# A change to a kernel

A Trainium2 kernel in raw Bass. Each change is traced through the code before it is run; then its result is given, and at the end why.

## The inputs

From the reference program:

~~~python
D_MODEL = 1024
BATCH = 1
SEQ = 512
DEPTH = 1
HEAD_DIM = 64
ATTN_WIDTH = D_MODEL // 2
N_ATTN_HEADS = ATTN_WIDTH // HEAD_DIM
N_KV_HEADS = 2
KV_WIDTH = N_KV_HEADS * HEAD_DIM
WINDOW = 128
BLOCK = 128
ROPE_THETA = 500000.0
ROTARY_DIM = HEAD_DIM // 4
POOL_WINDOWS = (2, 4, 8, 16)
N_POOL_GROUPS = len(POOL_WINDOWS)
POOL_WIDTH = D_MODEL // 2
POOL_GROUP_WIDTH = POOL_WIDTH // N_POOL_GROUPS
MIX_WIDTH = ATTN_WIDTH + POOL_WIDTH
IN_WIDTH = ATTN_WIDTH + 2 * KV_WIDTH + POOL_WIDTH
D_FF = 2816
EPS = 1e-6
DEPTH_2 = 2
CHUNK = 64
ROPE_THETA_2 = 10000.0
A_Q_HEADS = (D_MODEL // 2) // HEAD_DIM
A_KV_HEADS = A_Q_HEADS // 4
A_WINDOW = 128
A_PREV_CHUNKS = A_WINDOW // CHUNK
B_KEY_DIM = 128
B_VAL_DIM = 128
B_HEADS = (D_MODEL // 2) // B_VAL_DIM
B_BLOCK = 32
C_HEADS = D_MODEL // HEAD_DIM
C_PREV_CHUNKS = 8
REL_CLIP = 128
CONV_WIDTH = 3
A_Q_DIM = A_Q_HEADS * HEAD_DIM
A_KV_DIM = A_KV_HEADS * HEAD_DIM
B_QK_DIM = B_HEADS * B_KEY_DIM
B_V_DIM = B_HEADS * B_VAL_DIM
def setup_inputs(seed=0):
    out = dict(first_inputs(seed))
    for name, value in second_inputs(seed + 1).items():
        if name != "x":
            out[name + "_2"] = value
    return out
def setup_inputs(seed=0):
    import zlib
    import numpy as np
    out = dict(_drawn_inputs(seed))
    spreads = {}
    factors = {'sink_logits': 64.0, 'even_sinks_2': 64.0, 'hgrn_norm_w_2': 7.749, 'ffn_conv_b_2': 3.335}
    for name, (base, spread) in spreads.items():
        noise = np.random.default_rng([zlib.crc32(name.encode()), seed]).standard_normal(out[name].shape)
        drawn = base * np.exp(spread * noise) if base else spread * noise
        out[name] = jnp.asarray(drawn.astype(out[name].dtype))
    for name, factor in factors.items():
        out[name] = (out[name] * factor).astype(out[name].dtype)
    return out
~~~

## The kernel

This version passes the check below. Parts that the changes do not touch are left out, as marked.

~~~python
import concourse.bass as bass
import numpy as np
from concourse import mybir
from contextlib import ExitStack
F32 = mybir.dt.float32
F32R = mybir.dt.float32r
U32 = mybir.dt.uint32
U16 = mybir.dt.uint16
ALU = mybir.AluOpType
ACT = mybir.ActivationFunctionType
P = 128
T = 512
D = 1024
KD = D // P
F = 2816
KF = F // P
# ... lines 17 to 21 left out
HALF = T // 2
# ... lines 23 to 31 left out
SEVEN = ("up1", "up2", "up3", "up4")
PLAIN = 6
QUAD = KD // 2 * P
# ... lines 35 to 48 left out
    def __init__(self, name, kind, pairs, groups, evac, first=0, lead=0):
        self.name, self.kind, self.pairs, self.groups, self.evac = name, kind, pairs, groups, evac
# ... lines 51 to 69 left out
    _s.q0, _s.g0, _s.p0 = _q, _g, _p
# ... lines 71 to 76 left out
BY = {s.name: s for s in STAGES}
# ... lines 78 to 117 left out
def repeat(eng, n, body, first=0, last=0):
# ... lines 119 to 130 left out
def build(nc, x_t, vecs, weights, mixer_consts, pool_tab, small_consts, pool_w, sinks, rel_bias, out_t, scratch, skew, stop=None):
# ... lines 132 to 134 left out
    with ExitStack() as ctx:
        base = nc.sbuf_base
        place = [(base + 31) // 32 * 32]
        ROOM = T * 4
        def at(name, shape, dt, offset):
            return nc.alloc_sbuf_tensor_at(name, shape, dt, offset=offset)
# ... lines 141 to 144 left out
        def sem(name):
            return ctx.enter_context(nc.semaphore(name))
        act_at = place[0]
# ... lines 148 to 158 left out
        prod = new("prod", T)
# ... lines 160 to 173 left out
        proj = at("proj", [P, 24 * T], F32, act_at)
        mconst = at("mconst", [P, 2 * T + 384], F32, act_at + 24 * ROOM)
        swapped = at("swapped", [P, T], F32, act_at + 27 * ROOM)
# ... lines 177 to 180 left out
        squares = at("squares", [P, KD * T], F32, act_at)
        squares0 = at("squares0", [P, KD * T], F32, act_at + 32 * ROOM)
        squares1 = at("squares1", [P, KD * T], F32, act_at + 16 * ROOM)
# ... lines 184 to 189 stand in the diff
        xq32 = at("xq32", [P, 14 * XQ], F32, act_at + 32 * ROOM)
        open_hi = at("open_hi", [P, PAIR], F32R, x_at + 8 * ROOM)
        open_lo = at("open_lo", [P, PAIR], F32R, x_at + 12 * ROOM)
        y = at("y", [P, KD * T], F32, x_at)
        up_at = lambda n, words, k: at(n, [P, words], F32, act_at + k * ROOM)
        pool_at = act_at + 14 * ROOM
        pw = at("pw", [P, 4 * P], F32, pool_at)
        ptab = at("ptab", [P, 4 * TAIL], F32, pool_at + ROOM)
        csum = at("csum", [P, T + 1 + 2 * PAD], F32, pool_at + 6 * ROOM)
        pool_e = at("pool_e", [P, T + 1], F32, pool_at + 8 * ROOM)
# ... lines 200 to 209 left out
        s_t, reset, o_norm, o_sq = sq, gated, gate, prod
# ... lines 211 to 215 left out
        mask3 = at("mask3", [P, P], F32, spare_at)
        weigh_words, turned_words = weigh[:, :].bitcast(U16), turned[:, :].bitcast(U16)
        halves = at("halves", [P, 8 * T], U16, halves_at)
        crossed = [at(f"crossed{k}", [P, 4 * T], U16, o) for k, o in enumerate((sq_at, act_at + 26 * ROOM))]
# ... lines 220 to 223 left out
        raw_landed = [sem(f"raw_landed{k}") for k in range(2)]
# ... lines 225 to 257 left out
        ssum_ready = sem("ssum_ready")
# ... lines 259 to 334 left out
        hg_gated = sem("hg_gated")
        xq_sum, xq_hi_ready, xq_ready = sem("xq_sum"), sem("xq_hi_ready"), sem("xq_ready")
        seven_done = sem("seven_done")
        seven_kept = sem("seven_kept")
        w_summed = sem("w_summed")
        w_sum_hi_ready, w_sum_lo_ready = sem("w_sum_hi_ready"), sem("w_sum_lo_ready")
        fourth_ready = sem("fourth_ready")
        third_landed, copy_landed, fifth_landed = sem("third_landed"), sem("copy_landed"), sem("fifth_landed")
        NEG, ROW, INV = (tiny[:, 16 * k:16 * (k + 1)] for k in range(3))
        std4, inv4 = tiny[:, 112:116], tiny[:, 116:120]
        sink_col, neg_sink, decay = tiny[:, 80:96], tiny[:, 96:112], tiny[:, 128:192]
        h_sum, h_std, h_inv = tiny[:, 232:236], tiny[:, 236:240], tiny[:, 244:248]
        lb_m, lb_e, lb_s, lb, lb_rest = (tiny[:, 192 + 8 * k:200 + 8 * k] for k in range(5))
        IN, OUT = ("in1", "in2"), ("out1", "out2")
        def key_bias(n, lo, nk):
            off = (lo - (n - 1)) * P
            return mask[:, off:off + nk * P]
        def pool_gpsimd(eng):
            for g, w in enumerate(POOL_WINDOWS):
# ... lines 354 to 358 left out
                eng.tensor_tensor(pool_e[:, :], csum[:, PAD + half:PAD + half + T + 1], csum[:, PAD - half:PAD - half + T + 1],
                                  ALU.subtract).then_inc(csum_used, 1)
# ... lines 361 to 365 left out
                eng.tensor_tensor(own, gated[:, :], own, ALU.subtract).then_inc(pool_diff, 1)
# ... lines 367 to 446 left out
        def pair_load_act(eng, step):
# ... lines 448 to 452 left out
            eng.dma_start(raw[:, q % 2 * PAIR:(q % 2 + 1) * PAIR], weights[st.name][q - st.q0]).then_inc(raw_landed[q % 2], 16)
        def slot_act(eng, i):
# ... lines 455 to 466 left out
            if s == 0 and 0 <= c < KD:
                eng.wait_ge(w_weighed, NPARTS * (c + 1))
                eng.activation(chunk(mix_hi, c), pair_bank(c), ACT.Copy).then_inc(w_mix_hi, 1)
# ... lines 470 to 477 left out
        def slot_dve(eng, i, link, between=lambda: None):
# ... lines 479 to 515 left out
            if s == 0 and 0 <= c < KD:
                eng.wait_ge(w_mix_hi, c + 1)
                eng.tensor_tensor(chunk(mix_lo, c), pair_bank(c), chunk(mix_hi, c).bitcast(F32), ALU.subtract).then_inc(w_mix, 1)
# ... lines 519 to 627 left out
        def grouped_act(eng, a, i):
            u0 = a * GSTEPS[0]
            u = i - 2
            if 0 <= u < GSTEPS[a]:
# ... lines 632 to 636 left out
                eng.activation(g_turned_at(a, u)[:, :, 0:w], both[:, :, 0:w], ACT.Copy).then_inc(g_copied, 1)
            c = mixed_at(a, i)
            if c is not None:
                eng.wait_ge(g_weighed, u0 + len(GPARTS[a]) * (c + 1))
                eng.activation(chunk(mix_hi, c), pair_bank(c), ACT.Copy).then_inc(mix_hi_ready, 1)
# ... lines 642 to 649 left out
        def grouped_dve(eng, a, i, link):
# ... lines 651 to 675 left out
            if c is not None:
                eng.wait_ge(mix_hi_ready, KD * a + 4 + c + 1)
                eng.tensor_tensor(chunk(mix_lo, c), pair_bank(c), chunk(mix_hi, c).bitcast(F32), ALU.subtract).then_inc(mix_ready, 1)
# ... lines 679 to 694 left out
        def rope_dve(eng, a, j):
# ... lines 696 to 701 left out
            eng.tensor_tensor(prod[:, :], swapped[:, :], sin, ALU.mult).then_inc(g_rope_read, 1)
            eng.wait_ge(g_rope_read, r + 1)
            eng.wait_ge(rope_cos, r + 1)
            eng.tensor_tensor(tile_at(a, j), up[:, :], prod[:, :], ALU.add).then_inc(g_rope_done, 1)
# ... lines 706 to 775 left out
        def hgrn_act(eng, g):
# ... lines 777 to 797 left out
            if 0 <= hd < 4 and e == 7:
                eng.wait_ge(hg_tp, 2 * hd + 1)
                eng.activation(chunk(hf, hd), bank(O_BANK), ACT.Copy).then_inc(hg_tb, 1)
            if 0 <= hd < 4 and e == 13:
                eng.wait_ge(hg_tp, 2 * hd + 2)
                eng.activation(chunk(hv, hd), bank(O_BANK), ACT.Copy).then_inc(hg_ta, 1)
# ... lines 804 to 814 left out
            if 0 <= hd < 4 and e == 15:
                eng.wait_ge(hg_gated, hd + 1)
                eng.activation(chunk(mix_hi, 4 + hd), chunk(hg, hd), ACT.Copy).then_inc(mix_hi_ready, 1)
        def hgrn_begin_dve(eng, link):
# ... lines 819 to 822 left out
            eng.tensor_tensor(lb_m[:, 4:8], lb1, lb_s[:, 0:4], ALU.subtract).then_inc(lb_ready, 1)
# ... lines 824 to 827 left out
        def hgrn_dve(eng, g, link):
# ... lines 829 to 849 left out
            if g == 57:
                eng.wait_ge(hg_cum, 1)
                cum = hc[:, :].rearrange("p (b l) -> p b l", l=HGRN_BLOCK)
                eng.tensor_tensor(hf.rearrange("p (b l) -> p b l", l=HGRN_BLOCK),
                                  cum[:, :, HGRN_BLOCK - 1:HGRN_BLOCK].to_broadcast([P, 4 * NHB, HGRN_BLOCK]), cum,
                                  ALU.subtract).then_inc(hg_diff, 1)
# ... lines 856 to 927 left out
        def tail_product(m, hf):
            return (gate, gated, prod, up)[m % 4] if hf else (gate, gated, prod)[m % 3]
# ... lines 930 to 961 left out
        def quad(t, n, count=1):
            return t[:, n * QUAD:(n + count) * QUAD]
# ... lines 964 to 966 left out
            return slice((7 + n) * XQ, (7 + n + count) * XQ)
        def seven_index(st, f):
            return SEVEN.index(st.name) * (KF - PLAIN) + f - PLAIN
# ... lines 970 to 975 stand in the diff
        def first_piece(t, j):
            w = KD * P // X_LOADS
            return t[:, 0:PAIR].rearrange("p (a k) -> p a k", a=2)[:, :, j * w:(j + 1) * w]
        @block.sync
        def _(sp):
            for st in stages:
                src = weights[st.name]
                def load(i, s, st=st, src=src):
# ... lines 984 to 986 left out
                    if st.kind == "in":
                        n = PAIR
                        a = src[i * 2 + s] if isinstance(i, int) else src[bass.ds(i * 2 + s, 1)].rearrange("a p w -> (a p) w")
                    else:
# ... lines 991 to 993 left out
                        a = src[m] if isinstance(i, int) else src[bass.ds(m, 1)].rearrange("a p w -> (a p) w")
                        a = a[:, c0:c0 + n]
                    if st.q0 == 0 and s == 0 and isinstance(i, int) and i == 0:
                        w = KD * T // X_LOADS
                        for j in range(X_LOADS):
                            done = raw_landed[0] if j == X_LOADS - 1 else first_landed[j]
# ... lines 1000 to 1006 left out
                    sp.dma_start(raw[:, slot * PAIR:slot * PAIR + n], a).then_inc(raw_landed[slot], 16)
# ... lines 1008 to 1054 left out
        def _(pe):
# ... lines 1056 to 1060 left out
            def mean_squares(r):
                pe.wait_ge(small_landed, 16)
                pe.wait_ge(ssum_ready, KD * (r + 1))
# ... lines 1064 to 1076 left out
            def mean_half(hf, st):
                apart = 2 if hf and st.name in OUTS_HALVED else 1
                if hf:
                    pe.wait_ge(ssum_ready, KD * (st.stat + 1) - apart)
                    pe.wait_ge(sq_ready, KD * (st.stat + 1))
                else:
                    if st.name in DOWNS:
                        pe.wait_ge(ssum_ready, KD * st.stat + KD - 1)
# ... lines 1085 to 1087 left out
                for b in (2 * hf, 2 * hf + 1):
                    own = bank(STATS_BANK)[:, b:b + 1]
                    ins = pe.matmul(own, ssum[:, b * P:(b + 1) * P], mean_d[:, 0:1], start=True, stop=False)
                    if b % 2:
                        ins.then_inc(ssum_ready if hf else a_sum, apart)
# ... lines 1093 to 1179 left out
            def first_pair_pe(st):
                before = stages[stages.index(st) - 1]
# ... lines 1182 to 1184 left out
                for hf in range(2):
                    for k in range(KD):
                        if hf == 0 and k == 0 and not gated_pair:
                            pe.wait_ge(lo_rounded, q + 1)
                            pe.wait_ge(evacuated, st.g0 - 1)
                            pe.wait_ge(a_evac, halves_up_to(before))
# ... lines 1191 to 1220 left out
            def values_pe(st):
                before = BY["down3"]
                n0, q = HALVED.index(before.name), st.q0
                for hf in range(2):
                    for kk in range(4):
                        if hf == 0 and kk == 0:
                            pe.wait_ge(lo_rounded, q + 1)
                            pe.wait_ge(evacuated, st.g0 - 1)
                            pe.wait_ge(a_evac, halves_up_to(before))
# ... lines 1230 to 1315 left out
            def seven_pe(st, f):
                n, q = seven_index(st, f), st.q0 + f
                ra, rb, rc = seven_banks(st, f)
# ... lines 1319 to 1342 left out
                pe.wait_ge(w_sum_lo_ready, 3 * n + 1)
                quarter(ra, of_sum(0), 4, False).then_inc(seven_done, 1)
                quarter(rb, of_pair(8), 1, True).then_inc(seven_done, 1)
                pe.wait_ge(seven_kept, 3 * n + 2)
                pe.wait_ge(w_sum_lo_ready, 3 * n + 2)
                quarter(ra, of_sum(1), 5, False).then_inc(seven_done, 1)
                pe.wait_ge(seven_kept, 3 * n + 3)
                pe.wait_ge(w_sum_lo_ready, 3 * n + 3)
                quarter(rb, of_sum(2), 3, False).then_inc(seven_done, 1)
# ... lines 1352 to 1393 left out
            def weave_out_pe(pe, st, a):
                for g in range(1, KD * KD // (2 if a else 1) + 1):
# ... lines 1396 to 1408 left out
                    elif end:
# ... lines 1410 to 1413 left out
            for st in stages:
# ... lines 1415 to 1421 left out
                    split_pe(pe, st)
                elif st.name in OUT:
                    weave_out_pe(pe, st, OUT.index(st.name))
                elif st.kind == "in":
# ... lines 1426 to 1432 stand in the diff
                            slot = (st.q0 + s) % 2
                            opens = isinstance(i, int) and i == 0 and s == 0 and not mixed
                            if opens and halves:
# ... lines 1436 to 1445 left out
                            elif i:
                                pe.wait_ge(evacuated, st.g0)
                            for k in range(KD):
# ... lines 1449 to 1470 left out
                                if s == 1 and isinstance(i, int) and i == 0 and not mixed:
                                    if k == stats_at:
# ... lines 1473 to 1507 left out
        def round_weights(eng, q, i, per):
            slot = q % 2
            wait(eng, raw_landed[slot], 16 * (q // 2 + 1) + 8 * per * i)
# ... lines 1511 to 1513 left out
            eng.activation(w_hi[:, w], raw[:, w], ACT.Copy).then_inc(hi_rounded, 1)
        def round_piece(eng, piece):
            if piece:
                q, p = piece
                if p == 0:
                    eng.wait_ge(raw_landed[q % 2], 16 * (q // 2 + 1))
                    eng.wait_ge(pair_done, q - 1)
                w = piece_of(q, p)
                eng.activation(w_hi[:, w], raw[:, w], ACT.Copy).then_inc(hi_piece, 1)
# ... lines 1523 to 1530 left out
        def rest_weights(eng, q, i, per):
            slot = q % 2
            wait(eng, hi_rounded, whole_rounds(q) + per * i)
            n = PAIR_TILES[q] * P
            w = slice(slot * PAIR, slot * PAIR + n)
            eng.tensor_tensor(w_lo[:, w], raw[:, w], w_hi[:, w].bitcast(F32), ALU.subtract).then_inc(lo_rounded, 1)
        def square(eng, r, m, src, parity):
            wait_act(eng, ssum_ready, KD * r + m - 1)
            eng.activation(chunk(sq, parity), src, ACT.Square).then_inc(sq_ready, 1)
        def add_square(eng, r, m, parity):
            wait(eng, sq_ready, KD * r + m + 1)
            wait(eng, ssum_ready, KD * r + m)
            eng.tensor_tensor(ssum[:, :], ssum[:, :], chunk(sq, parity), ALU.add).then_inc(ssum_ready, 1)
        def square_apart(eng, r, m):
            eng.activation(chunk(squares_at(r), m), chunk(h, m), ACT.Square).then_inc(sq_ready, 1)
        def sum_squares(eng, r, link):
# ... lines 1547 to 1551 left out
            eng.tensor_tensor(ssum[:, :], own[:, 0:T], own[:, T:2 * T], ALU.add).then_inc(ssum_ready, KD)
        def round_x(eng, n, m, col):
            eng.activation(chunk(x_source(n), m), chunk(h, m), ACT.Copy, scale=column(vec, col + m)).then_inc(x_hi_ready, 1)
        def rest_x(eng, n, m, col):
            wait(eng, x_hi_ready, KD * n + m + 1)
            eng.scalar_tensor_tensor(chunk(x_source(n), KD + m), chunk(h, m), column(vec, col + m),
                                     chunk(x_source(n), m).bitcast(F32), ALU.mult, ALU.subtract).then_inc(x_ready, 1)
        @block.scalar
        def _(eng):
# ... lines 1561 to 1563 left out
            def square_half(st, hf, m=KD - 1):
                before = halves_up_to(st) - KD + m
                if hf == 0:
                    eng.wait_ge(a_evac, before + 1)
                    if st.name in DOWNS:
                        eng.wait_ge(ssum_ready, KD * st.stat + m - 1)
                    elif m >= 2:
                        eng.wait_ge(a_sum, before - 1)
                else:
                    eng.wait_ge(evacuated, st.g0 + st.groups - KD + m + 1)
                    eng.wait_ge(ssum_ready, KD * st.stat + m - 1)
                src = half_chunk(h if st.evac == "add" else y, m, hf)
                eng.activation(half_chunk(sq, m % 2, hf), src, ACT.Square).then_inc(sq_ready if hf else a_sq, 1)
# ... lines 1577 to 1591 left out
            def break_out_act(st, bar):
                q = st.q0 + st.pairs
                for m in range(KD):
                    if m < 3:
                        round_piece(eng, (q - 1, m + 1))
                    elif m < 7:
                        if m == 3:
                            eng.wait_ge(raw_landed[q % 2], 16 * (q // 2 + 1))
# ... lines 1600 to 1608 left out
            def next_weights_piece(st, q, p):
                if p == 0:
                    eng.wait_ge(raw_landed[(q + 1) % 2], 16 * ((q + 1) // 2 + 1))
# ... lines 1612 to 1660 left out
            def break_act(st, bar):
                q = st.q0 + st.pairs
                eng.wait_ge(raw_landed[(q - 1) % 2], 16 * ((q - 1) // 2 + 1))
                eng.wait_ge(pair_done, q - 2)
                for part in range(2):
                    eng.activation(last_part(w_hi, q - 1, part), last_part(raw, q - 1, part), ACT.Copy)\
# ... lines 1667 to 1670 left out
                if not ends:
                    eng.wait_ge(raw_landed[q % 2], 16 * (q // 2 + 1))
                    eng.activation(tile_half(w_hi, q, 1), tile_half(raw, q, 1), ACT.Copy).then_inc(tile1_hi, 1)
                square_half(st, 0)
                root_half(st, 0)
                if ends:
                    square_half(st, 1)
                    root_half(st, 1)
                    for m in (1, 3, 5, 7):
                        eng.wait_ge(tail_pe, m // 2 + 1)
                        eng.activation(half_chunk(h, m, 1), tail_bank(st, m)[:, cols(1)], ACT.Copy).then_inc(tail_act, 1)
                    return
                eng.wait_ge(pair_done, q - 1)
                eng.activation(tile_half(w_hi, q, 0), tile_half(raw, q, 0), ACT.Copy).then_inc(hi_rounded, 1)
                (value_chunks_act if st.name == "down3" else chunks_act)(st, bar, q)
            def first_tap(st, f):
                layer = SEVEN.index(st.name) - 2
# ... lines 1688 to 1692 left out
                eng.wait_ge(gate_ready, f0 + 1 + f)
                wait(eng, prod_ready, f0 + f)
                eng.activation(gated[:, :], gate[:, :], ACT.Silu if f0 < 2 * KF else ACT.Gelu).then_inc(gated_ready, 1)
            def round_pair_summed(st, f):
                n, q = seven_index(st, f), st.q0 + f
                if st.evac == "conv":
                    eng.wait_ge(third_landed, 16 * (n - 2 * (KF - PLAIN) + 1))
                else:
                    eng.wait_ge(w_summed, summed(st, f, 2))
                eng.wait_ge(pair_done, q - 1)
                w = slice(q % 2 * PAIR, (q % 2 + 1) * PAIR)
                eng.activation(w_hi[:, w], raw[:, w], ACT.Copy).then_inc(hi_rounded, 1)
            def round_sum(st, f, c):
                n = seven_index(st, f)
                if st.evac == "conv" and c == 1:
                    eng.wait_ge(fifth_landed, 16 * (n - 2 * (KF - PLAIN) + 1))
                else:
# ... lines 1710 to 1716 stand in the diff
            def round_act(st, f, f0):
                a = SEVEN.index(st.name)
                last = (KF - PLAIN) * (a + 1) - 1
                if f < 4:
                    eng.wait_ge(w_sum_lo_ready, 3 * (last + 1))
                elif f < 10:
# ... lines 1723 to 1726 left out
                eng.activation(chunk(act, act_hi(f)), own_act(f), ACT.Copy).then_inc(prod_hi, 1)
            def round_quarters(a, *groups):
                for j in groups:
                    eng.wait_ge(xq_sum, a + 1)
                    c, count = 2 * j, min(2, 7 - 2 * j)
                    eng.activation(xq[:, xq_hi_at(c, count)], xq32[:, xq_lo_at(c, count)], ACT.Copy).then_inc(xq_hi_ready, 1)
            def plain_act(st, f, f0):
                a, conv = SEVEN.index(st.name), st.evac == "conv"
# ... lines 1735 to 1739 left out
                if conv and f < PLAIN - 1:
# ... lines 1741 to 1752 left out
            def seven_act(st, f, f0):
                nxt, a = f + 1, SEVEN.index(st.name)
# ... lines 1755 to 1758 left out
                ra, rb, _ = seven_banks(st, f)
                more = nxt < KF
                if st.evac == "conv" and f > PLAIN:
                    silu(f - 1, f0)
                wait(eng, fourth_ready, n)
                keep(prod[:, 0:HALF], ra, 6 * n + 1)
                if f == PLAIN and st.evac == "silu":
                    silu(f - 1, f0)
                if f == PLAIN and st.evac == "conv":
                    first_tap(st, f - 1)
                if more:
                    round_pair_summed(st, nxt)
                else:
                    round_weights(eng, st.q0 + KF, 0, 0)
                    for j in range(2):
                        round_act(st, j, f0)
# ... lines 1775 to 1786 stand in the diff
                    round_sum(st, nxt, 2)
                    return
                if more:
                    round_sum(st, nxt, 1)
                    round_sum(st, nxt, 2)
                else:
                    for j in range(3, 8 if st.evac == "silu" else 6):
                        round_act(st, j, f0)
                    if st.evac == "conv":
# ... lines 1796 to 1799 left out
                if not more:
# ... lines 1801 to 1806 left out
            eng.activation(tiny[:, 250:251], vec[:, 0:1], ACT.Copy)
            for j in range(X_LOADS):
                last = j == X_LOADS - 1
                eng.wait_ge(raw_landed[0] if last else first_landed[j], 16)
                eng.activation(first_piece(w_hi, j), first_piece(raw, j), ACT.Copy).then_inc(hi_rounded if last else first_hi, 1)
# ... lines 1812 to 1814 left out
            eng.wait_ge(raw_landed[1], 16)
            for p in range(4):
                eng.activation(k_piece(w_hi, 1, p), k_piece(raw, 1, p), ACT.Copy).then_inc(hi_rounded if p == 3 else second_hi, 1)
            for m in range(KD):
                square_apart(eng, 0, m)
            for st in stages:
                if st.name in IN:
                    a = IN.index(st.name)
                    end = KD * st.groups
                    for g in range(1, end + 1):
# ... lines 1825 to 1835 left out
                        if g == end - 12:
                            eng.wait_ge(g_v_ps, a + 1)
                            eng.activation(g_vtok[a][:, :], pair_bank(0), ACT.Copy).then_inc(g_v_done, 1)
# ... lines 1839 to 1857 left out
                if st.name == "in3":
                    for g in range(1, IN3_STEPS + 1):
# ... lines 1860 to 1868 left out
                        if 41 <= g <= 44 or 61 <= g <= 64:
# ... lines 1870 to 1877 left out
                            eng.activation(chunk(v_tok, NB * fh + n), bank(b), ACT.Copy, scale=inv4[:, n:n + 1]).then_inc(w_v_done, 1)
# ... lines 1879 to 1905 left out
                def pair_step(i, s, per, st=st, f0=f0):
# ... lines 1907 to 1926 left out
                    if st.evac in ("silu", "conv"):
                        wait_act(eng, prod_ready, f0 + 1 + f)
                        eng.activation(chunk(act, f), prod[:, :], ACT.Copy).then_inc(prod_hi, 1)
# ... lines 1930 to 1951 left out
        def _(eng):
# ... lines 1953 to 1981 left out
            def add_square_half(st, hf, m=KD - 1):
                before = halves_up_to(st) - KD + m
                if hf:
                    eng.wait_ge(sq_ready, KD * st.stat + m + 1)
                    eng.wait_ge(ssum_ready, KD * st.stat + m)
                else:
                    eng.wait_ge(a_sq, before + 1)
                    if st.name in DOWNS:
                        eng.wait_ge(ssum_ready, KD * st.stat + m)
                    else:
                        eng.wait_ge(a_sum, before)
                eng.tensor_tensor(ssum[:, cols(hf)], ssum[:, cols(hf)], half_chunk(sq, m % 2, hf), ALU.add)\
                    .then_inc(ssum_ready if hf else a_sum, 1)
# ... lines 1995 to 2000 left out
            def scale_half(st, bar, m, hf):
# ... lines 2002 to 2030 left out
                if not hf and m % 3 == 2 and bar["x_index"] is None:
                    eng.wait_ge(a_scaled, KD * post + m + 1)
                    own = half_chunk(h, m, hf)
                    eng.tensor_tensor(own, own, prod[:, cols(hf)], ALU.add).then_inc(tail_dve, 1)
# ... lines 2035 to 2088 left out
            def value_chunks_dve(st, bar, q):
                order = tiles_in_order(st)
                for i in range(len(order) + 2):
# ... lines 2092 to 2097 left out
                    if i == 1:
                        eng.wait_ge(hi_rounded, whole_rounds(q))
                        eng.tensor_tensor(tile_half(w_lo, q, 0), tile_half(raw, q, 0), tile_half(w_hi, q, 0).bitcast(F32),
                                          ALU.subtract).then_inc(lo_rounded, 1)
# ... lines 2102 to 2110 left out
            def second_half_dve(st, bar, q):
# ... lines 2112 to 2124 left out
                eng.tensor_tensor(ssum[:, :], own[:, 0:T], own[:, T:2 * T], ALU.add).then_inc(ssum_ready, KD)
            def break_dve(st, bar):
                q, n = st.q0 + st.pairs, DOWNS.index(st.name)
                eng.wait_ge(last_hi, n + 1)
                eng.tensor_tensor(last_part(w_lo, q - 1, 0), last_part(raw, q - 1, 0), last_part(w_hi, q - 1, 0).bitcast(F32),
                                  ALU.subtract).then_inc(last_lo, 1)
# ... lines 2131 to 2138 left out
                eng.tensor_tensor(last_part(w_lo, q - 1, 1), last_part(raw, q - 1, 1), last_part(w_hi, q - 1, 1).bitcast(F32),
                                  ALU.subtract).then_inc(lo_rounded, 1)
                add_square(eng, st.stat, KD - 2, 0)
                ends = bar["x_index"] is None
                if not ends:
                    eng.wait_ge(tile1_hi, n + 1)
                    link(eng.tensor_tensor(tile_half(w_lo, q, 1), tile_half(raw, q, 1), tile_half(w_hi, q, 1).bitcast(F32), ALU.subtract))
# ... lines 2146 to 2159 left out
                for m in range(KD + 2):
                    if m < KD:
                        scale_half(st, bar, m, 0)
                    if m == 1:
                        eng.wait_ge(hi_rounded, whole_rounds(q))
                        eng.tensor_tensor(tile_half(w_lo, q, 0), tile_half(raw, q, 0), tile_half(w_hi, q, 0).bitcast(F32),
                                          ALU.subtract).then_inc(lo_rounded, 1)
# ... lines 2167 to 2174 left out
                second_half_dve(st, bar, q)
            def sum_pair(st, f):
                n, q = seven_index(st, f), st.q0 + f
                own = raw[:, q % 2 * PAIR:(q % 2 + 1) * PAIR]
                g1, _, u1, u2 = (quad(own, k) for k in range(4))
                wait(eng, w_sum_lo_ready, 3 * n)
                if st.evac == "conv":
                    eng.wait_ge(third_landed, 16 * (n - 2 * (KF - PLAIN) + 1))
                else:
                    eng.wait_ge(raw_landed[q % 2], 16 * (q // 2 + 1))
                    eng.tensor_tensor(quad(w_sum, 1), g1, u1, ALU.add).then_inc(w_summed, 1)
                    eng.wait_ge(w_summed, summed(st, f, 1))
                    eng.tensor_tensor(u1, u1, u2, ALU.add).then_inc(w_summed, 1)
                    eng.wait_ge(w_summed, summed(st, f, 2))
                eng.tensor_tensor(quad(w_sum, 0), g1, u1, ALU.add).then_inc(w_summed, 1)
            def fourth_sum(st, f):
                q = st.q0 + f
                eng.wait_ge(w_summed, summed(st, f, 3))
# ... lines 2193 to 2199 stand in the diff
                eng.tensor_tensor(chunk(act, act_lo(f)), own_act(f), chunk(act, act_hi(f)).bitcast(F32), ALU.subtract)\
                    .then_inc(act_ready, 1)
            def gated_product(st, f, f0):
                eng.wait_ge(gated_ready, f0 + f + 1)
                if f < PLAIN:
                    eng.wait_ge(evacuated, st.g0 + f + 1)
                    eng.tensor_tensor(own_act(f), gated[:, :], own_act(f), ALU.mult).then_inc(prod_ready, 1)
                    return
                ra, _, _ = seven_banks(st, f)
                eng.wait_ge(pair_done, st.q0 + f + 1)
                eng.scalar_tensor_tensor(own_act(f)[:, 0:HALF], ra, -1.0, gated[:, 0:HALF], ALU.mult, ALU.mult).then_inc(evacuated, 1)
                eng.wait_ge(fourth_ready, seven_index(st, f) + 1)
                eng.scalar_tensor_tensor(own_act(f)[:, HALF:T], up[:, HALF:T], -1.0, gated[:, HALF:T], ALU.mult, ALU.mult)\
                    .then_inc(prod_ready, 1)
            def scaled_quarters(st):
                for k in range(KD):
# ... lines 2216 to 2219 left out
                    ins = eng.scalar_tensor_tensor(to, own, column(vec, SEVEN_NORM[SEVEN.index(st.name)] + k), by,
                                                   ALU.mult, ALU.mult)
                link(ins)
            def sum_quarters(st, part):
                x11, x21, x12, x22, s2, s1, s4 = (xq32[:, xq_lo_at(c)] for c in range(7))
                if part == 0:
                    link(eng.tensor_tensor(s1, x22, x21, ALU.subtract))
                    link(eng.scalar_tensor_tensor(s2, s1, -1.0, x11, ALU.mult, ALU.subtract))
                else:
                    eng.tensor_tensor(x21, x11, x21, ALU.subtract)
                    eng.scalar_tensor_tensor(s4, x12, -1.0, s2, ALU.mult, ALU.subtract).then_inc(xq_sum, 1)
            def rest_quarters(st, j):
                a, c, count = SEVEN.index(st.name), 2 * j, min(2, 7 - 2 * j)
                eng.wait_ge(xq_hi_ready, 4 * a + j + 1)
                eng.tensor_tensor(xq[:, xq_lo_at(c, count)], xq32[:, xq_lo_at(c, count)],
                                  xq[:, xq_hi_at(c, count)].bitcast(F32), ALU.subtract).then_inc(xq_ready, 1)
            def other_taps(st, f):
                layer = SEVEN.index(st.name) - 2
# ... lines 2238 to 2244 left out
            def conv_dve(st, f, f0):
                n, nxt = seven_index(st, f), f + 1
                ra, rb, rc = seven_banks(st, f)
                more = nxt < KF
                other_taps(st, f - 1)
                if f > PLAIN:
                    rest_sum(st, f, 2)
                if more:
                    sum_pair(st, nxt)
                if f > PLAIN:
                    gated_product(st, f - 1, f0)
                if more:
                    fourth_sum(st, nxt)
                eng.wait_ge(seven_kept, 3 * n + 1)
# ... lines 2259 to 2270 stand in the diff
                eng.wait_ge(seven_done, 6 * n + 5)
                wait(eng, prod_ready, f0 + f if f > PLAIN else f0)
                eng.tensor_tensor(up[:, HALF:T], ra, prod[:, HALF:T], ALU.add).then_inc(fourth_ready, 1)
                if not more:
# ... lines 2275 to 2283 stand in the diff
                    other_taps(st, f)
                    rest_act(st, 5, f0)
            def plain_dve(st, f, f0):
                conv = st.evac == "conv"
                b = 5 if f == 0 else 2 * ((st.g0 + f) % 2)
                eng.wait_ge(pair_done, st.q0 + f + 1)
                if conv:
# ... lines 2291 to 2296 left out
                if f == 3 and conv:
                    sum_quarters(st, 1)
                if 0 < f < PLAIN - 2:
                    rest_weights(eng, st.q0 + f + 2, 0, 0)
                if f == PLAIN - 2:
                    rest_weights(eng, st.q0 + PLAIN, 0, 0)
                    rest_sum(st, PLAIN, 0)
                if f == 1:
                    gated_product(st, 0, f0)
                if conv and f < PLAIN - 1:
                    other_taps(st, f)
                if f == 1:
                    scaled_quarters(st)
                    if not conv:
                        sum_quarters(st, 0)
                        sum_quarters(st, 1)
                if f == 2 and conv:
# ... lines 2314 to 2316 left out
                if 0 < f < PLAIN - 1:
                    gated_product(st, f, f0)
# ... lines 2319 to 2328 left out
            def seven_dve(st, f, f0):
# ... lines 2330 to 2335 left out
                n, nxt = seven_index(st, f), f + 1
                ra, rb, rc = seven_banks(st, f)
                more = nxt < KF
# ... lines 2339 to 2354 left out
                eng.tensor_tensor(up[:, HALF:T], ra, prod[:, HALF:T], ALU.add).then_inc(fourth_ready, 1)
# ... lines 2356 to 2361 left out
                eng.tensor_tensor(gate[:, HALF:T], rb, up[:, 0:HALF], ALU.add).then_inc(gate_ready, 1)
# ... lines 2363 to 2392 left out
            for st in stages:
                if st.name in IN:
# ... lines 2395 to 2398 left out
                    for g in range(1, end + 1):
# ... lines 2400 to 2427 left out
                        if a == 0 and g in (26, 34, 42, 50):
                            p = (g - 26) // KD
                            eng.wait_ge(mix_hi_ready, p + 1)
                            eng.scalar_tensor_tensor(chunk(mix_lo, 4 + p), bank(4 + p), column(vec, COL["pool_scale"] + p),
                                                     chunk(mix_hi, 4 + p).bitcast(F32), ALU.mult, ALU.subtract).then_inc(mix_ready, 1)
# ... lines 2433 to 2511 left out
                if st.kind == "in" and st.evac in ("silu", "conv", "project"):
# ... lines 2513 to 2515 left out
                    eng.wait_ge(rstd_ready, ("up1", "in1", "up2", "in2", "up3", "in3", "up4").index(st.name) + 1)
# ... lines 2517 to 2535 left out
                def pair_step(i, s, per, st=st, f0=f0, conv0=conv0, layer=layer):
# ... lines 2537 to 2541 left out
                    if st.evac in ("silu", "conv"):
# ... lines 2543 to 2564 left out
                        eng.tensor_tensor(prod[:, :], gated[:, :], up[:, :], ALU.mult).then_inc(prod_ready, 1)
# ... lines 2566 to 2584 left out
                    if st.evac not in ("silu", "conv"):
                        next_weights(i, s, per)
                    if st.evac in ("silu", "conv"):
                        wait(eng, prod_hi, f0 + 1 + f)
                        eng.tensor_tensor(chunk(act, KF + f), prod[:, :], chunk(act, f).bitcast(F32), ALU.subtract)\
                            .then_inc(act_ready, 1)
                if st.name in SEVEN:
# ... lines 2592 to 2594 left out
                elif st.woven:
                    pass
                elif st.kind == "in":
# ... lines 2598 to 2613 left out
        def _(eng):
# ... lines 2615 to 2620 left out
            eng.wait_ge(far_ready, 1)
            eng.dma_start(scratch[:, 0:3 * P], shifted[0:16, 2:2 + 3 * P]).then_inc(table_landed, 16)
            eng.wait_ge(table_landed, 48)
            eng.dma_start(skew.rearrange("h (p w) -> h p w", w=5 * P + 1)[:, :, 0:5 * P],
                          scratch[:, None, :].to_broadcast([16, P, 5 * P])).then_inc(table_landed, 16)
            def sums_by_transfer(st, f):
# ... lines 2627 to 2641 stand in the diff
                        sums_by_transfer(st, f)
                if st.name == "in3":
                    eng.wait_ge(pair_done, st.q0)
                    eng.dma_start(mask3[:, :], mixer_consts[2][:, 2 * T:2 * T + P]).then_inc(const_landed, 16)
# ... lines 2646 to 2766 left out
~~~

## The check

Each version is built for the chip and then run in the instruction-level simulator with its race detector on. The run must end, and the outputs must be finite and agree with the reference within bounds. A version can fail by a data race, a semaphore race, a deadlock, NaN or inf, wrong values, a read of memory that it has not written, or a refusal by the build. The simulator fills memory that was never written with NaN and refuses most reads of bytes that still belong to an earlier tile.

## Change 1, to the kernel above

~~~diff
--- before.py
+++ after.py
@@ -184,6 +184,7 @@
         x_open = at("x_open", [P, 2 * KD * T], F32R, act_at)
         act32 = at("act32", [P, KF * T], F32, act_at)
         w_sum = at("w_sum", [P, 3 * QUAD], F32, act_at + 22 * ROOM)
+        w_sum_odd = at("w_sum_odd", [P, QUAD], F32, act_at + 31 * ROOM)
         w_sum_hi = at("w_sum_hi", [P, 3 * QUAD], F32R, act_at + 25 * ROOM)
         w_sum_lo = at("w_sum_lo", [P, 3 * QUAD], F32R, act_at + 28 * ROOM)
         xq = at("xq", [P, 14 * XQ], F32R, act_at + 32 * ROOM)
@@ -970,6 +971,10 @@
         def summed(st, f, count):
             n, whole = seven_index(st, f), 2 * (KF - PLAIN)
             return 4 * n + count if n < whole else 4 * whole + 2 * (n - whole) + count - 2
+        def sum_at(st, f, c):
+            if c == 1 and st.evac == "conv" and f % 2:
+                return w_sum_odd[:, :]
+            return quad(w_sum, c)
         def seven_banks(st, f):
             b = 2 * ((st.g0 + f) % 2)
             return bank(b)[:, 0:HALF], bank(b + 1)[:, 0:HALF], bank(5 + f % 2)[:, 0:HALF]
@@ -1426,7 +1431,7 @@
                     mixed = st.evac in ("add", "hold")
                     r_hi, r_lo = (mix_hi, mix_lo) if mixed else (x_source(st.x_index)[:, 0:KD * T], x_source(st.x_index)[:, KD * T:])
                     ready = (mix_ready, KD * ("out1", "out2", "out3").index(st.name)) if mixed else (x_ready, KD * st.x_index)
-                    stats_at = {"up1": 5, "up2": 2, "up3": 3, "up4": 3}[st.name]
+                    stats_at = {"up1": 5, "up2": 2, "up3": 4, "up4": 4}[st.name]
                     halves = st.name in ("up3", "up4")
                     def body(i, u=2, st=st, r_hi=r_hi, r_lo=r_lo, ready=ready, mixed=mixed, stats_at=stats_at, halves=halves):
                         for s in range(u):
@@ -1710,7 +1715,7 @@
                     eng.wait_ge(w_summed, summed(st, f, (3, 4, 4)[c]))
                 if n:
                     eng.wait_ge(seven_done, 6 * (n - 1) + (3, 5, 6)[c])
-                eng.activation(quad(w_sum_hi, c), quad(w_sum, c), ACT.Copy).then_inc(w_sum_hi_ready, 1)
+                eng.activation(quad(w_sum_hi, c), sum_at(st, f, c), ACT.Copy).then_inc(w_sum_hi_ready, 1)
             def keep(to, own, done):
                 eng.wait_ge(seven_done, done)
                 eng.activation(to, own, ACT.Copy).then_inc(seven_kept, 1)
@@ -1775,12 +1780,14 @@
                 wait(eng, prod_ready, f0 + f if f > PLAIN else f0)
                 keep(up[:, 0:HALF], ra, 6 * n + 3)
                 if f == PLAIN and st.evac == "conv":
+                    keep(prod[:, HALF:T], rb, 6 * n + 4)
                     silu(f - 1, f0)
                 if more:
                     round_sum(st, nxt, 0)
                 else:
                     round_act(st, 2, f0)
-                keep(prod[:, HALF:T], rb, 6 * n + 4)
+                if not (f == PLAIN and st.evac == "conv"):
+                    keep(prod[:, HALF:T], rb, 6 * n + 4)
                 if st.evac == "conv" and more:
                     round_sum(st, nxt, 1)
                     first_tap(st, f)
@@ -2193,7 +2200,7 @@
                 eng.tensor_tensor(quad(w_sum, 2), quad(w_sum, 0), quad(raw[:, q % 2 * PAIR:(q % 2 + 1) * PAIR], 1), ALU.add).then_inc(w_summed, 1)
             def rest_sum(st, f, c):
                 eng.wait_ge(w_sum_hi_ready, 3 * seven_index(st, f) + c + 1)
-                eng.tensor_tensor(quad(w_sum_lo, c), quad(w_sum, c), quad(w_sum_hi, c).bitcast(F32), ALU.subtract)\
+                eng.tensor_tensor(quad(w_sum_lo, c), sum_at(st, f, c), quad(w_sum_hi, c).bitcast(F32), ALU.subtract)\
                     .then_inc(w_sum_lo_ready, 1)
             def rest_act(st, f, f0):
                 eng.wait_ge(prod_hi, f0 + f + 1)
@@ -2259,12 +2266,11 @@
                 eng.wait_ge(seven_done, 6 * n + 2)
                 eng.wait_ge(gate_ready, f0 + f)
                 eng.tensor_tensor(shifted[:, 2:2 + HALF], rc, prod[:, 0:HALF], ALU.add)
-                rest_weights(eng, st.q0 + nxt, 0, 0)
-                if f == PLAIN:
-                    gated_product(st, f - 1, f0)
-                elif more:
+                if f > PLAIN:
+                    rest_weights(eng, st.q0 + nxt, 0, 0)
+                if f > PLAIN and more:
                     rest_sum(st, nxt, 0)
-                else:
+                if not more:
                     for j in range(3):
                         rest_act(st, j, f0)
                 eng.wait_ge(seven_kept, 3 * n + 3)
@@ -2275,9 +2281,12 @@
                     for j in range(3, 5):
                         rest_act(st, j, f0)
                 if f == PLAIN:
-                    rest_sum(st, nxt, 0)
+                    rest_weights(eng, st.q0 + nxt, 0, 0)
                 eng.wait_ge(seven_done, 6 * n + 6)
                 eng.tensor_tensor(shifted[:, 2 + HALF:], rb, up[:, 0:HALF], ALU.add).then_inc(u_ready, 1)
+                if f == PLAIN:
+                    rest_sum(st, nxt, 0)
+                    gated_product(st, f - 1, f0)
                 if more:
                     rest_sum(st, nxt, 1)
                 else:
@@ -2627,15 +2636,19 @@
                 n, q = seven_index(st, f), st.q0 + f
                 j = n - 2 * (KF - PLAIN)
                 own, src = raw[:, q % 2 * PAIR:(q % 2 + 1) * PAIR], weights[st.name][f]
+                if f == PLAIN:
+                    eng.wait_ge(ssum_ready, KD * (st.stat + 1))
+                    copy_gate(st, f)
                 eng.wait_ge(raw_landed[q % 2], 16 * (q // 2 + 1))
                 eng.dma_start(quad(own, 2), quad(own, 3), accum_op=ALU.add).then_inc(third_landed, 16)
-                if f == PLAIN:
-                    eng.wait_ge(ssum_ready, KD * (st.stat + 1))
-                else:
-                    eng.wait_ge(w_sum_lo_ready, 3 * n - 1)
-                eng.dma_start(quad(w_sum, 1), quad(src, 0)).then_inc(copy_landed, 16)
                 eng.wait_ge(copy_landed, 16 * (j + 1))
-                eng.dma_start(quad(w_sum, 1), quad(src, 2), accum_op=ALU.add).then_inc(fifth_landed, 16)
+                eng.dma_start(sum_at(st, f, 1), quad(src, 2), accum_op=ALU.add).then_inc(fifth_landed, 16)
+                if f + 1 < KF:
+                    if f > PLAIN:
+                        eng.wait_ge(w_sum_lo_ready, 3 * n - 1)
+                    copy_gate(st, f + 1)
+            def copy_gate(st, f):
+                eng.dma_start(sum_at(st, f, 1), quad(weights[st.name][f], 0)).then_inc(copy_landed, 16)
             for st in stages:
                 if st.name in ("up3", "up4"):
                     for f in range(PLAIN, KF):
~~~

### Trace

1. The hunks, in order.
   - `w_sum_odd` is a QUAD buffer at `act_at + 31 * ROOM`.
   - `sum_at` sends c=1 of odd conv steps to it.
   - `stats_at` for up3/up4 goes from 3 to 4 (PE, statistics bank).
   - `round_sum` (ACT) and `rest_sum` (DVE) read through `sum_at`.
   - At f=PLAIN of a conv stage, ACT's `keep(prod[:, HALF:T], ...)` moves before `silu`.
   - In `conv_dve` at f=6, `rest_weights`, `rest_sum(nxt, 0)` and `gated_product` move later.
   - `sums_by_transfer` issues the gate copy one step ahead, touching `copy_landed`, `third_landed` and `fifth_landed`.

2. Space. ROOM is 512*4 = 2048 bytes and QUAD is 4*128 = 512 words, also 2048 bytes. `w_sum` takes rooms 22-24, `w_sum_hi` 25-27, `w_sum_lo` 28-30, and `xq` starts at 32. Room 31 is therefore free between them. `act32` takes rooms 0-21, `squares1` 16-23 and `squares0` 32-39. Nothing printed that is live during the summed steps stands in room 31.

3. Could the act tiles written at the end of up3 land in room 31 too early? `act_hi` and `act_lo` are not printed. The first `round_act` (f=0 and 1, ACT order) waits `w_sum_lo_ready >= 3 * (last + 1)`, which includes `rest_sum(21, 1)`, the last read of `w_sum_odd` (21 is odd). Later act tiles follow on the same strict queue. The space closes.

4. Are the bytes written under the new name before a read? With n=32 at f=6, `copy_gate(6)` fills `quad(w_sum, 1)`, and `copy_gate(7)` fills `w_sum_odd`. Step 7 waits `copy_landed >= 32` and adds `quad(src, 2)` to `sum_at(7, 1)`. ACT's `round_sum(7, 1)` waits `fifth_landed >= 32`. `rest_sum` waits for `w_sum_hi_ready`. Writer and readers agree on parity, since each passes its own f. `conv` is the test on both sides, and `fourth_sum` still writes quad 2 from quad 0. For c 0 and 2 nothing changes.

5. Reuse. At f=7, n=33, the wait is `w_sum_lo_ready >= 98` = 3*32+2, so `rest_sum(6, 1)` is complete, and then `copy_gate(8)` overwrites `quad(w_sum, 1)`. At f=8 the wait is 101, step 7's c=1, before `copy_gate(9)` overwrites the odd buffer. At f=20 the wait covers step 19 and the copy is for 21. At f=21 the guard `f + 1 < KF` stops it. Copies: one for 6 and fifteen for 7..21, 16 in all, matching j+1 = 16; up4 continues from j=16, waiting for 17*16. At f=6 the copy for 7 has no lo wait, but no earlier step of this stage used room 31, and the stage is entered behind `ssum_ready >= KD * (st.stat + 1)`.

6. Can the accumulate overtake its copy? `eng.wait_ge(copy_landed, 16 * (j + 1))` stands between them. `copy_gate(f+1)` is issued only after that wait, so two copies never share `copy_landed` in flight. That closes.

7. `fifth_landed` and `third_landed`. Accumulate 6 is issued, then copy 7, third 7, the wait for copy 7, then accumulate 7. Nothing on the issuing engine waits for accumulate 6 itself. The Trainium skill's DMA page says two DMAs in flight sharing one semaphore can satisfy the first wait with the second's early engine increments, and that queue order is not completion order. Taken strictly, `fifth_landed >= 16*(j+1)` is exposed.
   Before the change `third_landed` had this shape: third 7 followed third 6 behind only copy 6's completion, the `ssum_ready` wait and `raw_landed` of the other slot. In `sums_by_transfer` the old `3 * n - 1` wait covered only third f-1. For accumulates the new order gives the same link, the later copy 7 being complete before accumulate 7. For thirds the link is weaker, since copy 7 is waited for only after third 7 is issued. Whether the gate of the raw load (lines 984 to 986, left out) orders third f before third f+1 is not visible. This stays open as the main risk, a semaphore race.

8. Do the two outstanding accumulates touch the same bytes? Step 6 uses `quad(w_sum, 1)` and step 7 `w_sum_odd`; the thirds use opposite raw slots. No data race follows.

9. Does moving the `ssum_ready` wait before third 6 close a cycle? VectorE's `second_half_dve` supplies the last increment, `.then_inc(ssum_ready, KD)`; PE's `mean_squares` waits for it in the second pair at `stats_at`. That lies before pair 6 and needs nothing from the transfers. k=4 is within range(KD), and up1 already uses 5. The lines from 1473 are left out. No cycle is visible.

10. ACT at f=6. Order: keep prod low (3n+1), first_tap(5), round pair 7, keep up low (3n+2), keep prod high (3n+3), silu(5), `round_sum(7, 0)`. The moved keep waits `seven_done >= 6n+4`. PE issues that increment straight after 6n+3 and before its wait for `seven_kept >= 3n+2`, so it does not hang. The number of keeps is unchanged, because the second keep is guarded by the negated test. Does DVE's `prod[:, HALF:T]` have an old reader? `first_tap(5)` is before it on ACT, and `other_taps(5)` supplies the gate; their bodies are left out, but the low half of prod was already overwritten earlier at this step.

11. DVE at f=6. After the low `shifted` write it waits for kept 3n+3, now independent of silu. It adds into `up[:, HALF:T]`, runs `rest_weights(7)` (its `hi_rounded` comes from ACT's earlier `round_pair_summed`), waits 6n+6, writes high `shifted`, then runs `rest_sum(7, 0)` and `gated_product(5)`. `round_sum(7, 0)` follows silu(5), which needs gate_ready f0+6 (given by `other_taps(5)` at the top) and prod_ready f0+5. `gated_product(5)` uses `own_act(5)` and `gated`, neither of which the moved writes touch. `rest_sum` still runs c = 0, 1, 2, so `w_sum_lo_ready` keeps its meaning. `first_tap(6)` comes after silu(5) on ACT and `u_ready` on DVE. No deadlock.

12. PE at pair 7 needs `lo_rounded` and w_sum_lo 3n+1, both given without waiting for pair 7. For f > PLAIN the DVE order is as before, and at f=21 `rest_weights` and the three `rest_act` calls still run.

13. Weighing. Data, counts and the f=6 reorder close. The riskiest new access is the early `copy_gate(f + 1)`, closed by `eng.wait_ge(w_sum_lo_ready, 3 * n - 1)` and, at f=6, by the untouched room 31. The remaining danger is two accumulates or two thirds sharing a semaphore, a shape that already stood in the kernel for the thirds. The forecast is a pass, with a semaphore race as the likeliest failure.

Verdict before the run: it passes the check (chance of passing: 64 in 100).

### Result

The version failed with a semaphore race.

~~~text
SemaphoreRace: Pool (I-22321) increments semaphore 245:third_landed from 16 to 32 and is not ordered after Activation (I-15512)'s wait for it >= 16, which can be met by Pool (I-22316) (incremented it to 16) and also by this update: on hardware the wait may pass after either.
~~~

## Trying a fix

Step 7 found this fault: Pool's third for f=7 raises `third_landed` from 16 to 32 with nothing ordering it after f=6's increments or Activation's `round_pair_summed` wait for 16. Direct Pool waits supply that order, and give `fifth_landed` the same, which so far rests only on a copy.

~~~diff
--- before.py
+++ after.py
@@ -2637,4 +2637,7 @@
                 j = n - 2 * (KF - PLAIN)
                 own, src = raw[:, q % 2 * PAIR:(q % 2 + 1) * PAIR], weights[st.name][f]
+                if j:
+                    eng.wait_ge(third_landed, 16 * j)
+                    eng.wait_ge(fifth_landed, 16 * j)
                 if f == PLAIN:
                     eng.wait_ge(ssum_ready, KD * (st.stat + 1))
~~~

At step j both semaphores stand at 16 * j once every earlier accumulate has landed, so each new increment follows all the increments that Activation's and Vector's waits count. Both accumulates were issued by Pool before these waits and their own gates are already passed, so no cycle arises, and up4 starts at 16 * 16 correctly. The early gate copy and room 31 stay. A hidden second fault in the reordered f=6 code or a left-out user of room 31 is the remaining risk. Chance of passing: 80 in 100.

The patched version passed the check.

The pass confirms that waiting for the earlier increments removes the race on `third_landed`; the patched version was not run on a chip. The wait on `third_landed` cures the fault. The wait on `fifth_landed` adds more order than needed, since copy 7 already stood between fifths 6 and 7. No run kept the first wait and left out the second. Placed before the third's `dma_start`, it gives up overlap of third 7 with fifth 6; just before the fifth's `dma_start` it would not.

## Why change 1 failed

The Trainium skill's DMA page says that all 16 engines post a software-generated DMA's increments, each strongly ordered after that engine's earlier writes. Before the change, copy 6 was issued after third 6, so its full count covered third 6 before third 7 was issued. That the checker credits this is likely, inferred from the passing kernel. On a chip, increments of a second transfer in flight can fill the first's count, so `raw` could be read before its sum has landed (not run).

The trace in hindsight. Step 7 met the fault and let it go. It wrote that before the change third 7 followed third 6 "behind only copy 6's completion", and took this for the same exposed shape, when that completion was the protection. It noted "For thirds the link is weaker", then left the question to the gate of the raw load.

The printed Pool lines already show the missing link: in the new order the only waits between third 6 and third 7 are for copy 6, issued earlier, and `raw_landed`, which counts a load and not the third sum.

Step 13 is false where it calls this "a shape that already stood in the kernel for the thirds" and forecasts a pass on it. Step 7's worry about the fifths has less behind it: copy 7 is issued after fifth 6 and waited for before fifth 7, so the patched version did not need its wait on `fifth_landed`. Step 6's conclusion on the copies holds.

To carry over. When a change moves a DMA ahead of another on one queue, list which earlier transfers its completion wait used to cover, and, where a wait counts only the earlier of two transfers sharing a semaphore, check that the later is still ordered after the earlier one's increments, or after every wait that is meant to be met by those increments.
